# A change to a kernel

A Trainium2 kernel in Tile. Each change is traced through the code before it is run; then its result is given, and at the end why.

## The inputs

From the reference program:

~~~python
D_MODEL = 1024
BATCH = 1
SEQ = 512
DEPTH = 2
N_A_LAYERS = DEPTH // 2
N_B_LAYERS = DEPTH - N_A_LAYERS
HEAD_DIM = 64
N_HEADS = D_MODEL // (2 * HEAD_DIM)
D_FF = 2816
CONV_WIDTH = 3
Q_BLOCK = 128
NORM_EPS = 1e-6
kernel_name = "yoco_shortconv_diffattn_macaron"
_drawn_inputs = setup_inputs
def setup_inputs(seed: int = 0) -> dict:
    key = jax.random.key(seed)
    ks = jax.random.split(key, 16)
    D = D_MODEL
    nrm = lambda k, shape, fan_in: jax.random.normal(k, shape, jnp.float32) * fan_in ** -0.5
    x = jax.random.normal(ks[0], (BATCH, SEQ, D), jnp.float32)
    ffn_w_gu = nrm(ks[1], (DEPTH, 2, D, 2 * D_FF), D)
    ffn_w_down = nrm(ks[2], (DEPTH, 2, D_FF, D), D_FF)
    norm_g = 1.0 + 0.05 * jax.random.normal(ks[3], (DEPTH, 6, D), jnp.float32)
    conv_w_in = nrm(ks[4], (N_A_LAYERS, D, 3 * D), D)
    conv_k = nrm(ks[5], (N_A_LAYERS, CONV_WIDTH, D), CONV_WIDTH)
    conv_w_out = nrm(ks[6], (N_A_LAYERS, D, D), D)
    kv_norm_g = 1.0 + 0.05 * jax.random.normal(ks[7], (D,), jnp.float32)
    w_kv = nrm(ks[8], (D, 2 * D), D)
    attn_w_q = nrm(ks[9], (N_B_LAYERS, D, D), D)
    attn_lambda = 0.1 * jax.random.normal(ks[10], (N_B_LAYERS, 4, HEAD_DIM), jnp.float32)
    attn_subln_g = 1.0 + 0.05 * jax.random.normal(ks[11], (N_B_LAYERS, 2 * HEAD_DIM), jnp.float32)
    attn_w_o = nrm(ks[12], (N_B_LAYERS, D, D), D)
    return {"x": x, "ffn_w_gu": ffn_w_gu, "ffn_w_down": ffn_w_down, "norm_g": norm_g,
            "conv_w_in": conv_w_in, "conv_k": conv_k, "conv_w_out": conv_w_out,
            "kv_norm_g": kv_norm_g, "w_kv": w_kv, "attn_w_q": attn_w_q,
            "attn_lambda": attn_lambda, "attn_subln_g": attn_subln_g, "attn_w_o": attn_w_o}
def setup_inputs(seed=0):
    import zlib
    import numpy as np
    out = dict(_drawn_inputs(seed))
    spreads = {}
    factors = {}
    for name, (base, spread) in spreads.items():
        noise = np.random.default_rng([zlib.crc32(name.encode()), seed]).standard_normal(out[name].shape)
        drawn = base * np.exp(spread * noise) if base else spread * noise
        out[name] = __import__('jax').numpy.asarray(drawn.astype(out[name].dtype))
    for name, factor in factors.items():
        out[name] = (out[name] * factor).astype(out[name].dtype)
    return out
~~~

## The kernel

This version passes the check below.

~~~python
import math
from contextlib import ExitStack
import concourse.bass as bass
import concourse.tile as tile
from concourse import mybir
from concourse._compat import with_exitstack
from concourse.masks import make_identity
F32 = mybir.dt.float32
F32R = mybir.dt.float32r
BF16 = mybir.dt.bfloat16
I32 = mybir.dt.int32
AF = mybir.ActivationFunctionType
ALU = mybir.AluOpType
ET = mybir.EngineType
PSUM = bass.MemoryType.PSUM
DRAM = bass.MemoryType.DRAM
P = 128
D = 1024
S = 512
NT = S // P
KT = D // P
NF = 2816 // P
NH = 8
HD = 64
EPS = 1e-6
LAMBDA_INIT = 0.8 - 0.6 * math.exp(-0.3 * 1)
MASKED = 1e36
NHALF = 8
NWHOLE = 3
PLAIN = 4
LEFT = slice(0, 256)
RIGHT = slice(256, 512)
TAIL = 6
STAG = 3
CHAIN = 8.5
CHAIN_GAP = 5.0
FIRST = slice(0, 256)
SECOND = slice(256, 512)
ALL = slice(0, 512)
class Ahead:
    def __init__(self, make, bufs, count=None):
        self.make, self.bufs, self.count = make, bufs, count
        self.items, self.closed = [], set()
    def pump(self, upto=None):
        while self.count is None or len(self.items) < self.count:
            i = len(self.items)
            if upto is not None and i > upto:
                return
            if i >= self.bufs and (i - self.bufs) not in self.closed:
                return
            self.items.append(self.make(i))
    def get(self, i):
        self.pump(i if i >= len(self.items) else -1)
        return self.items[i]
    def done(self, i):
        self.closed.add(i)
        self.items[i] = None
        self.pump()
class Slots:
    def __init__(self, cap):
        self.cap, self.given = cap, []
    def free(self, n):
        i = len(self.given) - self.cap
        return all(self.given[j] for j in range(max(i, 0), max(i + n, 0)))
    def take(self):
        self.given.append(False)
        return len(self.given) - 1
    def give(self, i):
        self.given[i] = True
class Later:
    def __init__(self):
        self.now, self.queue = 0.0, []
    def tick(self, dt):
        self.now += dt
        while self.queue and self.queue[0][0] <= self.now:
            self.queue.pop(0)[1]()
    def add(self, delay, gap, fn):
        due = self.now + delay
        if self.queue:
            due = max(due, self.queue[-1][0] + gap)
        self.queue.append((due, fn))
    def keep(self, n):
        while len(self.queue) > n:
            self.queue.pop(0)[1]()
@with_exitstack
def trunk(ctx, tc, x, gu, dn, norm_g, cin, ck, cout, kvg, wk, wv, wq, lamp, subg, wo, out):
    nc = tc.nc
    const = ctx.enter_context(tc.tile_pool(name="const", bufs=1))
    small = ctx.enter_context(tc.tile_pool(name="small", bufs=1))
    hpool = ctx.enter_context(tc.tile_pool(name="hpool", bufs=1))
    xpool = ctx.enter_context(tc.tile_pool(name="xpool", bufs=1))
    wpool = ctx.enter_context(tc.tile_pool(name="wpool", bufs=1))
    work = ctx.enter_context(tc.tile_pool(name="work", bufs=1))
    psum = ctx.enter_context(tc.tile_pool(name="psum", bufs=1, space=PSUM))
    dram = ctx.enter_context(tc.tile_pool(name="dram", bufs=1, space=DRAM))
    later = Later()
    def acc_tile(name):
        return psum.tile([P, 2, 512], F32, tag="acc", bufs=3, name=name)
    def tp_tile(name):
        return psum.tile([P, 2, 512], F32, tag="tp", bufs=1, name=name)
    def col_pairs(ap):
        return [ap[i].rearrange("p u k c -> p u (k c)") for i in range(ap.shape[0])]
    def row_pairs(ap):
        v = ap.rearrange("(n u p) d -> n p u d", u=2, p=P)
        return [v[i] for i in range(v.shape[0])]
    half_slots, whole_slots = Slots(NHALF), Slots(NWHOLE)
    pairs, entries, index = [], [], {}
    def load_pair(i):
        raw = wpool.tile([P, 2, D], F32, tag="raw", bufs=2, name="raw")
        if i == 0:
            for u in range(2):
                nc.sync.dma_start(raw[:, u, :], pairs[i][:, u, :])
        else:
            nc.sync.dma_start(raw, pairs[i])
        return raw
    raws = Ahead(load_pair, 2)
    def half_tile():
        return wpool.tile([P, 2, 512], F32R, tag="wf", bufs=NHALF, name="wf"), (half_slots, half_slots.take())
    def whole_tile():
        return wpool.tile([P, 2, 2, 512], F32R, tag="wt", bufs=NWHOLE, name="wt"), (whole_slots, whole_slots.take())
    class Unit:
        def __init__(self, pair, u, whole):
            self.pair, self.u, self.whole = pair, u, whole
        def free(self):
            return whole_slots.free(1) if self.whole else half_slots.free(2)
        def make(self):
            raw = raws.get(self.pair)[:, self.u, :]
            if self.whole:
                w, slot = whole_tile()
                split(w[:, :, 0, :], w[:, :, 1, :], raw.rearrange("p (a b) -> p a b", a=2))
                self.halves, self.slots = [(w[:, a, 0, :], w[:, a, 1, :]) for a in range(2)], [slot]
            else:
                got = [half_tile() for _ in range(2)]
                self.slots = [slot for _, slot in got]
                self.halves = [(w[:, 0, :], w[:, 1, :]) for w, _ in got]
                for a, (hi, lo) in enumerate(self.halves):
                    nc.scalar.activation(hi, raw[:, a * 512:(a + 1) * 512], AF.Copy)
                for a, (hi, lo) in enumerate(self.halves):
                    nc.vector.tensor_tensor(lo, raw[:, a * 512:(a + 1) * 512], hi.bitcast(F32), ALU.subtract)
            if self.u:
                raws.done(self.pair)
        def first(self):
            got = [half_tile() for _ in range(2)]
            self.slots, self.halves = [slot for _, slot in got], [(w[:, 0, :], w[:, 1, :]) for w, _ in got]
            raw = raws.get(self.pair)[:, self.u, :]
            def low(a):
                hi, lo = self.halves[a]
                nc.vector.tensor_tensor(lo, raw[:, a * 512:(a + 1) * 512], hi.bitcast(F32), ALU.subtract)
            for a, (hi, lo) in enumerate(self.halves):
                nc.scalar.activation(hi, raw[:, a * 512:(a + 1) * 512], AF.Copy)
            return low
        def ready(self):
            pass
    class Sum:
        pending = []
        psum = None
        def __init__(self, pair, form, aside=False):
            self.pair, self.form, self.aside = pair, form, aside
        def free(self):
            return half_slots.free(1)
        def make(self):
            raw = raws.get(self.pair)
            a11, a12, a21, a22 = (raw[:, u, h * 512:(h + 1) * 512] for u in range(2) for h in range(2))
            w, slot = half_tile()
            hi, lo = w[:, 0, :], w[:, 1, :]
            self.halves, self.slots = [(hi, lo)], [slot]
            plain = {"a11": a11, "a12": a12, "a22": a22}.get(self.form)
            if plain is not None:
                nc.scalar.activation(hi, plain, AF.Copy)
                nc.gpsimd.tensor_tensor(lo, plain, hi.bitcast(F32), ALU.subtract)
                Sum.flush()
            else:
                if self.form == "s2":
                    Sum.psum = work.tile([P, 2, 512], F32, tag="gpost", bufs=1, name="sums") if self.aside \
                        else tp_tile("sums")
                s0, s1 = Sum.psum[:, 0, :], Sum.psum[:, 1, :]
                if self.form == "s2":
                    nc.vector.tensor_tensor(s0, a21, a22, ALU.add)
                    nc.vector.tensor_tensor(s1, s0, a11, ALU.subtract)
                    src = s1
                elif self.form == "s1":
                    src = s0
                elif self.form == "s3":
                    Sum.flush()
                    nc.vector.tensor_tensor(s0, a11, a21, ALU.subtract)
                    src = s0
                else:
                    Sum.flush()
                    nc.vector.tensor_tensor(s1, a12, s1, ALU.subtract)
                    src = s1
                nc.scalar.activation(hi, src, AF.Copy)
                Sum.flush()
                Sum.pending.append((self, lambda: nc.vector.tensor_tensor(lo, src, hi.bitcast(F32), ALU.subtract)))
            if self.form == FORMS[-1]:
                raws.done(self.pair)
        @staticmethod
        def flush():
            while Sum.pending:
                Sum.pending.pop(0)[1]()
        def ready(self):
            if any(e is self for e, _ in Sum.pending):
                Sum.flush()
    FORMS = ("a11", "s2", "s1", "s3", "a12", "s4", "a22")
    def add_units(key, srcs, kind):
        for j, src in enumerate(srcs):
            pairs.append(src)
            for u in range(2):
                index[key, 2 * j + u] = len(entries)
                entries.append(Unit(len(pairs) - 1, u, kind(2 * j + u)))
    def add_sums(key, f, src):
        pairs.append(src)
        for form in FORMS:
            index[key, f, form] = len(entries)
            entries.append(Sum(len(pairs) - 1, form, key == "gu10" and f == 0))
    def turns(at):
        return lambda j: (j + at) % 7 >= 4
    def add_gu(key, ap, first_whole, plain=PLAIN):
        srcs = col_pairs(ap)
        add_units(key, srcs[:plain], lambda j: first_whole <= j < first_whole + NWHOLE)
        for f in range(plain, NF):
            add_sums(key, f, srcs[f])
    add_gu("gu00", gu[0, 0], 1)
    add_units("dn00", row_pairs(dn[0, 0]), turns(0))
    add_units("cin", col_pairs(cin), turns(3))
    add_units("cout", row_pairs(cout), turns(3 + 24))
    add_gu("gu01", gu[0, 1], 1)
    add_units("dn01", row_pairs(dn[0, 1]), turns(0))
    add_units("k", col_pairs(wk), turns(3))
    add_units("v", row_pairs(wv), lambda j: j < NWHOLE)
    add_gu("gu10", gu[1, 0], 0, plain=0)
    add_units("dn10", row_pairs(dn[1, 0]), turns(0))
    add_units("q", col_pairs(wq), turns(3))
    add_units("wo", row_pairs(wo), turns(3 + KT))
    add_gu("gu11", gu[1, 1], 0)
    add_units("dn11", row_pairs(dn[1, 1]), turns(0))
    raws.count = len(pairs)
    class Weights:
        made = 0
        def pump(self, upto=None):
            while self.made < len(entries) and entries[self.made].free():
                if upto is not None and self.made > upto:
                    return
                self.made += 1
                entries[self.made - 1].make()
        def first(self):
            self.made = 1
            return entries[0].first()
        def get(self, *key):
            i = index[key]
            if i >= self.made:
                self.pump(i)
            assert i < self.made, key
            entries[i].ready()
            return entries[i].halves
        def done(self, *key):
            give(entries[index[key]].slots)
    def give(slots):
        for ring, i in slots:
            ring.give(i)
        weights.pump()
    weights = Weights()
    def proj(o, key, u, xk, cols, ks=range(KT), spread=False):
        w = weights.get(key, u)
        n = cols.stop - cols.start
        order = [(k, a, b) for k in ks for a, b in ((0, 0), (0, 1), (1, 0))]
        if spread:
            order = [(k, 0, 0) for k in ks] + [(k, 1, 0) for k in ks[:4]] + [(k, 0, 1) for k in ks] + \
                    [(k, 1, 0) for k in ks[4:]]
        for j, (k, a, b) in enumerate(order):
            c = slice(k % 4 * P, (k % 4 + 1) * P)
            nc.tensor.matmul(o[:, cols], w[k // 4][a][:, c], xk(k)[b][:, cols],
                             start=((k, a, b) == (0, 0, 0)), stop=((k, a) == (KT - 1, 1)))
            if j % 3 == 2:
                later.tick(3 * 0.21 * n / 512)
    def close(*key):
        weights.done(*key)
    def product(o, key, xk, first, last):
        hi, lo = weights.get(*key)[0]
        for k in range(4):
            c = slice(k * P, (k + 1) * P)
            xh, xl = xk(k)
            for a, b in ((hi, xh), (hi, xl), (lo, xh)):
                nc.tensor.matmul(o, a[:, c], b, start=(first and k == 0 and b is xh and a is hi),
                                 stop=(last and k == 3 and a is lo), skip_group_check=True)
            later.tick(3 * 0.21 * 256 / 512)
    def two_then_two(nf, tail, stag):
        seq = [(f, t) for f in range(nf - tail) for t in range(NT)]
        for g in ((0, 1), (2, 3)):
            seq += [(f, t) for f in range(nf - tail, nf - stag) for t in g]
            for t in g:
                seq += [(f, t) for f in range(nf - stag, nf)] + [(None, t)]
        return seq
    def down(key, seq, parts, finish, tp_token=0, bufs=3, after=lambda f: None):
        first, last, used = {}, {}, {}
        for n, (f, t) in enumerate(seq):
            if f is not None:
                first.setdefault(t, f)
                last[t], used[f] = f, n
        items, item_of, end_of = [], {}, {}
        open_items = {}
        for n, (f, t) in enumerate(seq):
            if f is None:
                continue
            it = open_items.get(f)
            if it is None or (bufs < NH and n - end_of[it] > 8):
                it = open_items[f] = len(items)
                items.append((f, []))
            items[it][1].append(t)
            item_of[n], end_of[it] = it, n
        ring = Ahead(lambda i: parts(items[i][0], items[i][1]), bufs, len(items))
        y = {}
        for n, (f, t) in enumerate(seq):
            if f is None:
                finish(t, y[t])
                continue
            if t not in y:
                if t >= 2:
                    later.keep(0)
                y[t] = tp_tile("y") if t == tp_token else acc_tile("y")
            w = weights.get(key, f)
            ph, pl = ring.get(item_of[n])(t)
            for a, b in ((ph, 0), (ph, 1), (pl, 0)):
                for c in range(2):
                    nc.tensor.matmul(y[t][:, c, :], a, w[c][b],
                                     start=(f == first[t] and a is ph and b == 0),
                                     stop=(f == last[t] and a is pl))
            later.tick(6 * 0.216)
            if end_of[item_of[n]] == n:
                ring.done(item_of[n])
            if used[f] == n:
                close(key, f)
                after(f)
    ident = const.tile([P, P], F32, name="ident")
    make_identity(nc, ident)
    mhalf = const.tile([P, 1], F32, name="mhalf")
    spacer = small.tile([P, 16], F32, name="spacer")
    nc.gpsimd.memset(spacer, 0.0)
    nc.gpsimd.memset(mhalf, -0.5)
    lp = const.tile([P, 4, HD], F32, name="lp")
    le = const.tile([P, 2], F32, name="le")
    sg = const.tile([P, P], F32, name="sg")
    nlam = const.tile([P, 1], F32, name="nlam")
    dist = const.tile([P, S], F32, name="dist")
    def lambda_constants():
        tc.keep_in_program_order(nc.sync.dma_start(lp, lamp.partition_broadcast(P)))
        tc.keep_in_program_order(nc.sync.dma_start(sg, subg.partition_broadcast(P)))
        lj = work.tile([P, HD], F32, tag="junk", bufs=1, name="lj")
        for j in range(2):
            nc.vector.tensor_tensor_reduce(out=lj, in0=lp[:, 2 * j, :], in1=lp[:, 2 * j + 1, :], op0=ALU.mult,
                                           op1=ALU.add, scale=1.0, scalar=0.0, accum_out=le[:, j:j + 1])
        nc.scalar.activation(le, le, AF.Exp)
        nc.vector.tensor_tensor(nlam, le[:, 1:2], le[:, 0:1], ALU.subtract)
        nc.vector.tensor_scalar(nlam, nlam, -LAMBDA_INIT, None, ALU.add)
        tc.keep_in_program_order(nc.vector.tensor_scalar(sg, sg, 1.0 - LAMBDA_INIT, None, ALU.mult))
    def distances():
        dist_i = work.tile([P, S], I32, tag="tmp", bufs=2, name="dist_i")
        nc.gpsimd.iota(dist_i, pattern=[[-1, S]], base=S - P, channel_multiplier=1)
        nc.vector.tensor_copy(dist, dist_i)
        nc.gpsimd.affine_select(out=dist, in_=dist, pattern=[[-1, S]], compare_op=ALU.is_ge, fill=MASKED,
                                base=S - P, channel_multiplier=1)
    h = [hpool.tile([P, D], F32, name=f"h{t}") for t in range(NT)]
    def bcast(row, tag):
        g = work.tile([P, D], F32, tag=tag, bufs=1, name=tag)
        tc.keep_in_program_order(nc.sync.dma_start(g, row.partition_broadcast(P)))
        return g
    def rstd(src, n, half=False, scale=1.0):
        junk = work.tile([P, D], BF16, tag="junk", bufs=1, name="junk")
        ss = small.tile([P, 1], F32, tag="ss", bufs=4, name="ss")
        nc.scalar.activation(junk[:, :n], src, AF.Square, scale=scale, accum_out=ss)
        m = 4.0 if half else 1.0
        b = small.tile([P, 1], F32, tag="rb", bufs=4, name="rb")
        nc.gpsimd.tensor_scalar(b, ss, m / n, m * EPS, ALU.mult, ALU.add)
        r = small.tile([P, 1], F32, tag="rs", bufs=4, name="rs")
        nc.gpsimd.tensor_tensor(r, b, mhalf, ALU.pow)
        return r
    def post_norm(t, y, g, half):
        yv = y.rearrange("p a b -> p (a b)")
        with tc.high_priority():
            r = rstd(yv, D, half)
            tmp = work.tile([P, D], F32, tag="tmp", bufs=2, name="tmp")
            nc.vector.tensor_tensor(tmp, yv, g, ALU.mult)
            nc.vector.scalar_tensor_tensor(h[t], tmp, r, h[t], ALU.mult, ALU.add)
    x_hi = xpool.tile([P, KT, S], F32R, name="x_hi")
    x_lo = xpool.tile([P, KT, S], F32R, name="x_lo")
    def new_xT():
        return x_hi, x_lo
    def split(hi, lo, src):
        nc.scalar.activation(hi, src, AF.Copy)
        nc.vector.tensor_tensor(lo, src, hi.bitcast(F32), ALU.subtract)
    def to_xT(xT):
        return lambda ps, cols: split(xT[0][:, :, cols], xT[1][:, :, cols], ps)
    def pre_norm(t, targets, delay, ps_tile=tp_tile):
        with tc.high_priority():
            r = rstd(h[t], D)
        for g, put in targets:
            with tc.high_priority():
                xn = work.tile([P, D], F32, tag="tmp", bufs=2, name="xn")
                nc.vector.tensor_tensor(xn, h[t], g, ALU.mult)
                nc.vector.tensor_scalar(xn, xn, r, None, ALU.mult)
            def transposes(xn=xn, put=put):
                ps = ps_tile("xps").rearrange("p a (b c) -> p (a b) c", c=P)
                for k in range(KT):
                    nc.tensor.transpose(ps[:, k, :], xn[:, k * P:(k + 1) * P], ident)
                with tc.high_priority():
                    put(ps, slice(t * P, (t + 1) * P))
            later.add(delay, CHAIN_GAP, transposes)
    def by_halves(jobs, n):
        later.keep(2)
        for j in jobs[:n]:
            j(FIRST)
        later.keep(0)
        for j in jobs[:n]:
            j(SECOND)
        for j in jobs[n:]:
            j(ALL)
    def xk_of(xT):
        return lambda k: (xT[0][:, k, :], xT[1][:, k, :])
    def raw_blocks(pool):
        blocks = {}
        def place(f):
            if f // KT not in blocks:
                blocks[f // KT] = pool.tile([P, KT, S], F32, tag="praw", bufs=3, name="praw")
            return blocks[f // KT][:, f % KT, :]
        return place
    def raw_parts(pool, praws):
        def parts(f, toks):
            a, n = toks[0] * P, len(toks) * P
            ps = pool.tile([P, 2, S], F32R, tag="pair", bufs=3, name="psp")
            split(ps[:, 0, :n], ps[:, 1, :n], praws[f][:, a:a + n])
            def at(t):
                c = slice(t * P - a, (t + 1) * P - a)
                return ps[:, 0, c], ps[:, 1, c]
            return at
        return parts
    class RightFactors:
        def __init__(self, pool, xT, place=None):
            self.hi, self.lo = xT
            self.x = place or pool.tile([P, KT, S], F32, tag="praw", bufs=3, name="xr")
            for k in range(0, KT, 2):
                nc.gpsimd.tensor_tensor(self.x[:, k:k + 2, :], self.hi[:, k:k + 2, :].bitcast(F32),
                                        self.lo[:, k:k + 2, :].bitcast(F32), ALU.add)
            self.b11, self.b12, self.b21, self.b22 = (self.x[:, 4 * h:4 * h + 4, t] for h in range(2)
                                                      for t in (LEFT, RIGHT))
            self.t, self.slots = {}, {}
        def keep(self, name, src):
            w, self.slots[name] = whole_tile()
            w = w.rearrange("p a b (c d) -> p a (b c) d", d=256)
            split(w[:, 0, :, :], w[:, 1, :, :], src)
            self.t[name] = lambda k: (w[:, 0, k, :], w[:, 1, k, :])
        def one_three(self):
            self.s = work.tile([P, 4, 256], F32, tag="tmp", bufs=2, name="t1")
            nc.vector.tensor_tensor(self.s, self.b12, self.b11, ALU.subtract)
            self.keep("t1", self.s)
            s = work.tile([P, 4, 256], F32, tag="tmp", bufs=2, name="t3")
            nc.vector.tensor_tensor(s, self.b22, self.b12, ALU.subtract)
            self.keep("t3", s)
        def two(self):
            nc.vector.tensor_tensor(self.s, self.b22, self.s, ALU.subtract)
            self.keep("t2", self.s)
            nc.vector.tensor_tensor(self.s, self.b21, self.s, ALU.subtract)
        def four(self):
            split(self.hi[:, 0:4, RIGHT], self.lo[:, 0:4, RIGHT], self.s)
            quarter = lambda h, t: lambda k: (self.hi[:, 4 * h + k, t], self.lo[:, 4 * h + k, t])
            self.t.update(t4=quarter(0, RIGHT), b11=quarter(0, LEFT), b21=quarter(1, LEFT), b22=quarter(1, RIGHT))
        def done(self, name):
            give([self.slots[name]])
    def ffn(pool, l, i, xT, finish, halves=True, right=None):
        key = f"{l}{i}"
        plain = 0 if right else PLAIN
        praws = [None] * NF
        place = raw_blocks(pool)
        tiles = {}
        def job(f, cols):
            if f not in tiles:
                tiles[f] = acc_tile("gu")
            ps = tiles[f]
            for s in range(2):
                proj(ps[:, s, :], "gu" + key, 2 * f + s, xk_of(xT), cols,
                     spread=(key == "00" and f == 0 and cols == FIRST))
                if cols.stop == S:
                    close("gu" + key, 2 * f + s)
            if cols.stop == S:
                sil = pool.tile([P, 2, S], F32, tag="pair", bufs=3, name="sil")[:, 0, :]
                nc.scalar.activation(sil, ps[:, 0, :], AF.Silu)
                praws[f] = place(f)
                nc.vector.tensor_tensor(praws[f], sil, ps[:, 1, :], ALU.mult)
        def seven(f, e):
            if e == 0:
                tiles["abc"] = [acc_tile(n) for n in "abc"]
            a, b, c = (t[:, e, LEFT] for t in tiles["abc"])
            tmp = work.tile([P, 4, 256], F32, tag="tmp", bufs=2, name="u")
            u1, u2, u3, g2 = (tmp[:, n, :] for n in range(4))
            su = pool.tile([P, 2, S], F32, tag="pair", bufs=3, name="su")
            def step(o, form, factor, first, last, then):
                product(o, ("gu" + key, f, form), right.t[factor], first, last)
                then()
                if f == NF - 1 and factor in right.slots:
                    right.done(factor)
                close("gu" + key, f, form)
            def after6():
                nc.vector.tensor_tensor(u2, b, u1, ALU.add)
            def after7():
                nc.vector.tensor_tensor(u3, b, u1, ALU.add)
                nc.vector.tensor_tensor(su[:, 1, RIGHT], c, u3, ALU.add)
            def after3():
                nc.vector.tensor_tensor(g2, c, u2, ALU.add)
                nc.scalar.activation(su[:, 0, RIGHT], g2, AF.Silu)
            def after4():
                nc.vector.tensor_tensor(su[:, 1, LEFT], b, u1, ALU.add)
                praws[f] = place(f)
                nc.gpsimd.tensor_tensor(praws[f], su[:, 0, :], su[:, 1, :], ALU.mult)
            step(a, "a11", "b11", True, True, lambda: nc.scalar.activation(u1, a, AF.Copy))
            step(b, "s2", "t2", True, True, after6)
            step(c, "s1", "t1", True, True, lambda: None)
            step(b, "s3", "t3", False, True, after7)
            step(a, "a12", "b21", False, True, lambda: nc.scalar.activation(su[:, 0, LEFT], a, AF.Silu))
            step(c, "s4", "b22", False, True, after3)
            step(b, "a22", "t4", False, True, after4)
        if halves:
            later.keep(2)
            for f in range(3):
                job(f, FIRST)
            later.keep(0)
            right = RightFactors(pool, xT)
        for f in range(plain):
            job(f, SECOND if halves and f < 3 else ALL)
            if f == 1:
                right.one_three()
            if f == 2:
                right.two()
        if plain:
            right.four()
        with tc.manual_schedule(engines={ET.DVE, ET.Activation, ET.Pool}):
            for f in range(plain, NF):
                seven(f, (f - plain) % 2)
        g_post = bcast(norm_g[l, 1 if i == 0 else 5], "gpost")
        st = finish()
        down("dn" + key, two_then_two(NF, TAIL, STAG), raw_parts(pool, praws), lambda t, y: st(t, y, g_post, True))
    def conv(pool, xT, finish):
        taps = const.tile([P, KT, 3], F32, name="taps")
        tc.keep_in_program_order(nc.sync.dma_start(taps, ck))
        lambda_constants()
        praws = [None] * KT
        place, place_u = raw_blocks(pool), raw_blocks(pool)
        tiles = {}
        def job_cz(ch):
            def go(cols):
                if ch not in tiles:
                    tiles[ch] = acc_tile("cz")
                ps = tiles[ch]
                for s in range(2):
                    proj(ps[:, s, :], "cin", 3 * ch + s, xk_of(xT), cols)
                    if cols.stop == S:
                        close("cin", 3 * ch + s)
                if cols.stop == S:
                    c = pool.tile([P, 2, S], F32, tag="pair", bufs=3, name="c")[:, 0, :]
                    nc.scalar.activation(c, ps[:, 0, :], AF.Copy)
                    u = place_u(ch)
                    nc.vector.tensor_tensor(u, c, ps[:, 1, :], ALU.mult)
                    cv = place(ch)
                    nc.vector.tensor_scalar(cv, u, taps[:, ch, 2:3], None, ALU.mult)
                    for sh in (1, 2):
                        nc.vector.scalar_tensor_tensor(cv[:, sh:], u[:, :S - sh], taps[:, ch, 2 - sh:3 - sh],
                                                       cv[:, sh:], ALU.mult, ALU.add)
                    praws[ch] = cv
            return go
        def job_b(ch):
            def go(cols):
                if (ch, "b") not in tiles:
                    tiles[ch, "b"] = acc_tile("b")
                ps = tiles[ch, "b"][:, 0, :]
                proj(ps, "cin", 3 * ch + 2, xk_of(xT), cols)
                if cols.stop == S:
                    close("cin", 3 * ch + 2)
                    nc.vector.tensor_tensor(praws[ch], praws[ch], ps, ALU.mult)
            return go
        jobs = []
        for ch in range(KT):
            jobs += [job_cz(ch), job_b(ch)]
        by_halves(jobs, 3)
        g_post = bcast(norm_g[0, 3], "gpost")
        st = finish()
        down("cout", two_then_two(KT, TAIL, STAG), raw_parts(pool, praws), lambda t, y: st(t, y, g_post, False))
    holder = {}
    def next_xT(row, make=new_xT, tp_token=0):
        def finish():
            g = bcast(row, "gpre")
            holder["xT"] = make()
            targets = [(g, to_xT(holder["xT"]))]
            def go(t, y, g_post, half):
                post_norm(t, y, g_post, half)
                pre_norm(t, targets, CHAIN, acc_tile if t < 2 and tp_token == 3 else tp_tile)
            return go
        return finish
    def store():
        def go(t, y, g_post, half):
            post_norm(t, y, g_post, half)
            nc.sync.dma_start(out[t * P:(t + 1) * P, :], h[t])
        return go
    kscr = dram.tile([NH, P, 2, S], F32, name="kscr")
    vscr = dram.tile([NT, P, D], F32, name="vscr")
    def kv_xT(pool):
        return tuple(pool.tile([P, KT, S], F32R, tag="praw", bufs=3, name="xkv") for _ in range(2))
    def shared_kv(pool, xkv):
        tiles = {}
        place = pool.tile([P, KT, S], F32, tag="praw", bufs=3, name="xr")
        def job(hd):
            def go(cols):
                pr = hd // 2
                if pr not in tiles:
                    tiles[pr] = acc_tile("kps")
                ps = tiles[pr][:, hd % 2, :]
                proj(ps, "k", hd, xk_of(xkv), cols)
                if cols.stop == S:
                    close("k", hd)
                    if hd % 2:
                        kk = place[:, hd - 1:hd + 1, :].bitcast(F32R)
                    else:
                        kk = pool.tile([P, 2, S], F32R, tag="pair", bufs=3, name="kk")
                    split(kk[:, 0, :], kk[:, 1, :], ps)
                    nc.gpsimd.dma_start(kscr[hd], kk.bitcast(F32))
            return go
        by_halves([job(hd) for hd in range(6)], 6)
        distances()
        g = bcast(norm_g[1, 0], "gpre")
        holder["xT"] = new_xT()
        for t in range(NT):
            if t % 2 == 0:
                job(6 + t // 2)(ALL)
                later.keep(0)
            pre_norm(t, [(g, to_xT(holder["xT"]))], CHAIN)
        later.keep(0)
        holder["right"] = right = RightFactors(pool, holder["xT"], place)
        made = iter((right.one_three, right.two, right.four))
        def parts(f, toks):
            def at(t):
                c = slice(t * P, (t + 1) * P)
                return xkv[0][:, f, c], xkv[1][:, f, c]
            return at
        def used(f):
            if f >= NWHOLE - 1:
                for fn in made:
                    fn()
                    break
        def finish(t, y):
            vs = place[:, 2 * t:2 * t + 2, :]
            nc.scalar.activation(vs[:, 0, :], y[:, 0, :], AF.Copy)
            nc.vector.tensor_copy(vs[:, 1, :], y[:, 1, :])
            nc.gpsimd.dma_start(vscr[t].rearrange("p (a b) -> p a b", a=2), vs)
        down("v", two_then_two(KT, 1, 1), parts, finish, after=used)
    def attention(xT, finish):
        with tc.tile_pool(name="att", bufs=1, reuse_waits="tile") as pool:
            tiles, qs, ks, vs = {}, {}, {}, {}
            early = 5
            def q_tile(hd):
                if hd >= early:
                    return spare
                if hd // 2 not in tiles:
                    tiles[hd // 2] = acc_tile("qps")
                return tiles[hd // 2][:, hd % 2, :]
            def q_done(hd):
                close("q", hd)
                ps = q_tile(hd)
                q = pool.tile([P, 2, S], F32R, tag="q", bufs=early, name="q")
                nc.scalar.activation(q[:, 0, :], ps, AF.Copy, scale=-HD ** -0.5)
                nc.vector.scalar_tensor_tensor(q[:, 1, :], ps, -HD ** -0.5, q[:, 0, :].bitcast(F32),
                                               ALU.mult, ALU.subtract)
                qs[hd] = q
            def q_job(hd):
                def go(cols):
                    proj(q_tile(hd), "q", hd, xk_of(xT), cols)
                    if cols.stop == S:
                        q_done(hd)
                return go
            def load_k(hd):
                kt = pool.tile([P, 2, S], F32R, tag="k", bufs=2, name="k")
                nc.sync.dma_start(kt.bitcast(F32), kscr[hd])
                bias = pool.tile([P, S], F32, tag="bias", bufs=2, name="bias")
                nc.gpsimd.tensor_scalar(bias, dist, 2.0 ** -(hd + 1), 0.0, ALU.mult, ALU.add)
                ks[hd] = kt, bias
            def load_v(hd):
                vs[hd] = pool.tile([P, NT, P], F32, tag="v", bufs=2, name="v")
                nc.sync.dma_start(vs[hd], vscr[:, :, hd * P:(hd + 1) * P].rearrange("t p e -> p t e"))
            load_k(0)
            by_halves([q_job(hd) for hd in range(early)], early)
            tp, misc = tp_tile("att_ps"), acc_tile("att_ps2")
            trs, av, spare = (tp[:, 0, :], misc[:, 1, :]), tp[:, 1, :], misc[:, 0, :]
            on, oT = {}, {}
            steps = [(hd, i) for hd in range(NH) for i in range(NT)]
            st = [{} for _ in steps]
            def scores(n):
                hd, i = steps[n]
                kt = ks[hd][0]
                rows, nn = slice(i * P, (i + 1) * P), max((i + 1) * P, 256)
                ps = acc_tile("sc")
                for c in range(2):
                    part = slice(c * HD, (c + 1) * HD)
                    for j, (a, b) in enumerate(((0, 0), (0, 1), (1, 0))):
                        nc.tensor.matmul(ps[:, c, :nn], qs[hd][part, a, rows], kt[part, b, :nn],
                                         start=(j == 0), stop=(j == 2))
                st[n]["ps"] = ps
            def biased(n):
                hd, i = steps[n]
                w = (i + 1) * P
                s = pool.tile([P, 2, S], F32, tag="s", bufs=2, name="s") if n % 2 else \
                    work.tile([P, 2, S], F32, tag="tmp", bufs=2, name="s")
                m = small.tile([P, 2], F32, tag="m", bufs=4, name="m")
                for c in range(2):
                    nc.vector.tensor_tensor_reduce(out=s[:, c, :w], in0=ks[hd][1][:, S - w:], in1=st[n]["ps"][:, c, :w],
                                                   op0=ALU.add, op1=ALU.min, scale=1.0, scalar=3e38,
                                                   accum_out=m[:, c:c + 1])
                st[n]["s"], st[n]["m"] = s, m
            def exps(n):
                w = (steps[n][1] + 1) * P
                s, m = st[n]["s"], st[n]["m"]
                z = small.tile([P, 2], F32, tag="z", bufs=4, name="z")
                for c in range(2):
                    nc.scalar.activation(s[:, c, :w], s[:, c, :w], AF.Exp, bias=m[:, c:c + 1], scale=-1.0,
                                         accum_out=z[:, c:c + 1])
                st[n]["z"] = z
            def combined(n):
                w = (steps[n][1] + 1) * P
                s, z = st[n]["s"], st[n]["z"]
                r = small.tile([P, 2], F32, tag="r", bufs=8, name="r")
                nc.vector.reciprocal(r, z)
                gm = small.tile([P, 1], F32, tag="gm", bufs=4, name="gm")
                nc.vector.scalar_tensor_tensor(gm, z[:, 0:1], r[:, 1:2], nlam, ALU.mult, ALU.mult)
                a = pool.tile([P, S], F32, tag="a", bufs=4, name="a")
                nc.vector.scalar_tensor_tensor(a[:, :w], s[:, 1, :w], gm, s[:, 0, :w], ALU.mult, ALU.add)
                st[n]["a"], st[n]["r"] = a, r
            def transposed(n):
                w, tr = (steps[n][1] + 1) * P, trs[n % 2]
                for j in range(w // P):
                    c = slice(j * P, (j + 1) * P)
                    nc.tensor.transpose(tr[:, c], st[n]["a"][:, c], ident)
                at = pool.tile([P, S], F32, tag="at", bufs=3, name="at")
                nc.scalar.activation(at[:, :w], tr[:, :w], AF.Copy)
                st[n]["at"] = at
            def values(n):
                hd, i = steps[n]
                o = av[:, i * P:(i + 1) * P]
                for j in range(i + 1):
                    nc.tensor.matmul(o, st[n]["at"][:, j * P:(j + 1) * P], vs[hd][:, j, :],
                                     start=(j == 0), stop=(j == i))
                r0 = st[n]["r"][:, 0:1]
                rr = small.tile([P, 1], F32, tag="rr", bufs=4, name="rr")
                nc.gpsimd.tensor_tensor(rr, rstd(o, P, scale=r0), r0, ALU.mult)
                st[n]["rs"] = rr
            def normed(n):
                hd, i = steps[n]
                if hd not in on:
                    on[hd] = pool.tile([P, S], F32, tag="on", bufs=3, name="on")
                nc.vector.scalar_tensor_tensor(on[hd][:, i * P:(i + 1) * P], av[:, i * P:(i + 1) * P],
                                               st[n]["rs"], sg, ALU.mult, ALU.mult)
                st[n].clear()
            def o_transposes(hd):
                if "t" not in oT:
                    oT["t"] = new_xT()
                hi, lo = oT["t"]
                for i in range(NT):
                    nc.tensor.transpose(spare[:, i * P:(i + 1) * P], on[hd][:, i * P:(i + 1) * P], ident)
                split(hi[:, hd, :], lo[:, hd, :], spare)
            N = len(steps)
            L_COMB = 1
            OT_AT = (12, 13, 17, 21, 25, 29)
            def iteration(n):
                ok = lambda d: 0 <= n - d < N
                if ok(L_COMB):
                    combined(n - L_COMB)
                if ok(L_COMB + 1):
                    transposed(n - L_COMB - 1)
                if ok(L_COMB + 2):
                    values(n - L_COMB - 2)
                if ok(0):
                    scores(n)
                    biased(n)
                    exps(n)
                if ok(L_COMB + 3):
                    normed(n - L_COMB - 3)
            for n in range(N):
                hd, i = steps[n]
                if i == 0:
                    if hd + 1 < NH:
                        load_k(hd + 1)
                    load_v(hd)
                iteration(n)
                nq = early + hd
                if nq < NH:
                    proj(q_tile(nq), "q", nq, xk_of(xT), ALL, range(2 * i, 2 * i + 2))
                    if i == NT - 1:
                        q_done(nq)
                if n in OT_AT:
                    o_transposes(OT_AT.index(n))
            for n in range(N, N + L_COMB + 4):
                later.add(0.0, 2.6, lambda n=n: iteration(n))
                if n == N:
                    later.add(0.0, 0.0, lambda: o_transposes(NH - 2))
            later.add(0.0, 2.6, lambda: o_transposes(NH - 1))
            g_post = bcast(norm_g[1, 3], "gpost")
            st_next = finish()
            def parts(f, toks):
                def at(t):
                    c = slice(t * P, (t + 1) * P)
                    hi, lo = oT["t"]
                    return hi[:, f, c], lo[:, f, c]
                return at
            seq = [(f, t) for f in range(6) for t in (0, 1)] + [(f, t) for f in (0, 1) for t in (2, 3)]
            for t in (0, 1):
                seq += [(f, t) for f in (6, 7)] + [(None, t)]
            seq += [(f, t) for f in range(2, 6) for t in (2, 3)]
            for t in (2, 3):
                seq += [(f, t) for f in (6, 7)] + [(None, t)]
            down("wo", seq, parts, lambda t, y: st_next(t, y, g_post, False), tp_token=3, bufs=NH)
    def idle_products(n):
        for _ in range(n):
            nc.tensor.matmul(idle[:, 0, :P], ident, ident, start=True, stop=True)
    with tc.manual_schedule():
        for t in range(2):
            nc.sync.dma_start(h[t], x[t * P:(t + 1) * P, :])
        g0 = work.tile([P, D], F32, tag="gpre", bufs=1, name="g0")
        nc.sync.dma_start(g0, norm_g[0, 0].partition_broadcast(P))
        raws.pump()
        for t in range(2, NT):
            nc.sync.dma_start(h[t], x[t * P:(t + 1) * P, :])
        holder["xT"] = new_xT()
        first = [(g0, to_xT(holder["xT"]))]
        idle = acc_tile("idle")
        idle_products(24)
        r = [rstd(h[t], D) for t in (0, 1)]
        places = []
        for t in (0, 1):
            xn = work.tile([P, D], F32, tag="tmp", bufs=2, name="xn")
            nc.vector.scalar_tensor_tensor(xn, h[t], r[t], g0, ALU.mult, ALU.mult)
            ps = (acc_tile if t else tp_tile)("xps").rearrange("p a (b c) -> p (a b) c", c=P)
            for k in range(KT):
                nc.tensor.transpose(ps[:, k, :], xn[:, k * P:(k + 1) * P], ident)
            places.append((ps, slice(t * P, (t + 1) * P)))
        idle_products(5)
        low = weights.first()
        hi, lo = holder["xT"]
        for ps, cols in places:
            nc.scalar.activation(hi[:, :, cols], ps, AF.Copy)
        low(0)
        for ps, cols in places:
            nc.vector.tensor_tensor(lo[:, :, cols], ps, hi[:, :, cols].bitcast(F32), ALU.subtract)
        low(1)
        weights.pump(1)
        weights.pump(2)
        for t in (2, 3):
            pre_norm(t, first, 6.0)
            weights.pump(3)
    with tc.tile_pool(name="big0", bufs=1, reuse_waits="tile") as pool:
        ffn(pool, 0, 0, holder["xT"], next_xT(norm_g[0, 2]))
        conv(pool, holder["xT"], next_xT(norm_g[0, 4]))
        ffn(pool, 0, 1, holder["xT"], next_xT(kvg, lambda: kv_xT(pool)))
        shared_kv(pool, holder["xT"])
        ffn(pool, 1, 0, holder["xT"], next_xT(norm_g[1, 2]), halves=False, right=holder["right"])
    attention(holder["xT"], next_xT(norm_g[1, 4], tp_token=3))
    with tc.tile_pool(name="big1", bufs=1, reuse_waits="tile") as pool:
        ffn(pool, 1, 1, holder["xT"], store)
def _col(w):
    import numpy as np
    n = w.shape[1] // P
    return np.ascontiguousarray(w.reshape(KT, P, n // 2, 2, P).transpose(2, 1, 3, 0, 4))
def kernel(**inputs):
    import numpy as np
    import concourse.bacc as bacc
    from concourse.bass_utils import run_bass_kernel_spmd
    v = {k: np.asarray(a) for k, a in inputs.items()}
    x = np.ascontiguousarray(v["x"].reshape(S, D))
    w = v["ffn_w_gu"]
    F = NF * P
    gu = np.empty((2, 2, NF, P, 2, KT, P), w.dtype)
    for l in range(2):
        for i in range(2):
            for s in range(2):
                part = w[l, i][:, s * F:(s + 1) * F].reshape(KT, P, NF, P)
                gu[l, i, :, :, s] = part.transpose(2, 1, 0, 3)
    ci = v["conv_w_in"][0]
    order = []
    for ch in range(KT):
        order += [D + ch * P, 2 * D + ch * P, ch * P]
    cin = _col(np.concatenate([ci[:, o:o + P] for o in order], axis=1))
    ck = np.ascontiguousarray(v["conv_k"][0].reshape(3, KT, P).transpose(2, 1, 0))
    wkv = v["w_kv"]
    arrays = {
        "x": x,
        "gu": gu,
        "dn": np.ascontiguousarray(v["ffn_w_down"]),
        "norm_g": np.ascontiguousarray(v["norm_g"]),
        "cin": cin,
        "ck": ck,
        "cout": np.ascontiguousarray(v["conv_w_out"][0]),
        "kvg": np.ascontiguousarray(v["kv_norm_g"]),
        "wk": _col(wkv[:, :D]),
        "wv": np.ascontiguousarray(wkv[:, D:]),
        "wq": _col(v["attn_w_q"][0]),
        "lamp": np.ascontiguousarray(v["attn_lambda"][0]),
        "subg": np.ascontiguousarray(v["attn_subln_g"][0]),
        "wo": np.ascontiguousarray(v["attn_w_o"][0]),
    }
    nc = bacc.Bacc("TRN2", target_bir_lowering=False, num_devices=1)
    args = {}
    for name, a in arrays.items():
        args[name] = nc.dram_tensor(name, a.shape, mybir.dt.from_np(a.dtype), kind="ExternalInput").ap()
    out = nc.dram_tensor("out", (S, D), F32, kind="ExternalOutput").ap()
    with tile.TileContext(nc) as tc:
        if True:
            trunk(tc, out=out, **args)
    r = run_bass_kernel_spmd(nc, [arrays], core_ids=[0])
    return r.results[0]["out"].reshape(1, S, D)
~~~

## The check

Each version is built for the chip and then run in the instruction-level simulator with its race detector on. The run must end, and the outputs must be finite and agree with the reference within bounds. A version can fail by a data race, a semaphore race, a deadlock, NaN or inf, wrong values, a read of memory that it has not written, or a refusal by the build. The simulator fills memory that was never written with NaN and refuses most reads of bytes that still belong to an earlier tile. Tile gives a tile its slot at its first write; tiles of one tag take their slots in the order in which the code first writes them, while other ready work may be reordered; a deadlock over slots is found when the kernel is built.

## Change 1, to the kernel above

~~~diff
--- before.py
+++ after.py
@@ -223,7 +223,7 @@
     add_units("dn00", row_pairs(dn[0, 0]), turns(0))
     add_units("cin", col_pairs(cin), turns(3))
     add_units("cout", row_pairs(cout), turns(3 + 24))
-    add_gu("gu01", gu[0, 1], 1)
+    add_gu("gu01", gu[0, 1], 0, plain=3)
     add_units("dn01", row_pairs(dn[0, 1]), turns(0))
     add_units("k", col_pairs(wk), turns(3))
     add_units("v", row_pairs(wv), lambda j: j < NWHOLE)
@@ -231,7 +231,7 @@
     add_units("dn10", row_pairs(dn[1, 0]), turns(0))
     add_units("q", col_pairs(wq), turns(3))
     add_units("wo", row_pairs(wo), turns(3 + KT))
-    add_gu("gu11", gu[1, 1], 0)
+    add_gu("gu11", gu[1, 1], 0, plain=3)
     add_units("dn11", row_pairs(dn[1, 1]), turns(0))
     raws.count = len(pairs)
     class Weights:
@@ -384,9 +384,9 @@
     x_lo = xpool.tile([P, KT, S], F32R, name="x_lo")
     def new_xT():
         return x_hi, x_lo
-    def split(hi, lo, src):
+    def split(hi, lo, src, low=nc.vector):
         nc.scalar.activation(hi, src, AF.Copy)
-        nc.vector.tensor_tensor(lo, src, hi.bitcast(F32), ALU.subtract)
+        low.tensor_tensor(lo, src, hi.bitcast(F32), ALU.subtract)
     def to_xT(xT):
         return lambda ps, cols: split(xT[0][:, :, cols], xT[1][:, :, cols], ps)
     def pre_norm(t, targets, delay, ps_tile=tp_tile):
@@ -436,16 +436,17 @@
         def __init__(self, pool, xT, place=None):
             self.hi, self.lo = xT
             self.x = place or pool.tile([P, KT, S], F32, tag="praw", bufs=3, name="xr")
-            for k in range(0, KT, 2):
-                nc.gpsimd.tensor_tensor(self.x[:, k:k + 2, :], self.hi[:, k:k + 2, :].bitcast(F32),
-                                        self.lo[:, k:k + 2, :].bitcast(F32), ALU.add)
+            for t in (LEFT, RIGHT):
+                for k in range(0, KT, 4):
+                    nc.gpsimd.tensor_tensor(self.x[:, k:k + 4, t], self.hi[:, k:k + 4, t].bitcast(F32),
+                                            self.lo[:, k:k + 4, t].bitcast(F32), ALU.add)
             self.b11, self.b12, self.b21, self.b22 = (self.x[:, 4 * h:4 * h + 4, t] for h in range(2)
                                                       for t in (LEFT, RIGHT))
             self.t, self.slots = {}, {}
-        def keep(self, name, src):
+        def keep(self, name, src, low=nc.vector):
             w, self.slots[name] = whole_tile()
             w = w.rearrange("p a b (c d) -> p a (b c) d", d=256)
-            split(w[:, 0, :, :], w[:, 1, :, :], src)
+            split(w[:, 0, :, :], w[:, 1, :, :], src, low)
             self.t[name] = lambda k: (w[:, 0, k, :], w[:, 1, k, :])
         def one_three(self):
             self.s = work.tile([P, 4, 256], F32, tag="tmp", bufs=2, name="t1")
@@ -453,20 +454,20 @@
             self.keep("t1", self.s)
             s = work.tile([P, 4, 256], F32, tag="tmp", bufs=2, name="t3")
             nc.vector.tensor_tensor(s, self.b22, self.b12, ALU.subtract)
-            self.keep("t3", s)
+            self.keep("t3", s, nc.gpsimd)
         def two(self):
             nc.vector.tensor_tensor(self.s, self.b22, self.s, ALU.subtract)
             self.keep("t2", self.s)
             nc.vector.tensor_tensor(self.s, self.b21, self.s, ALU.subtract)
         def four(self):
-            split(self.hi[:, 0:4, RIGHT], self.lo[:, 0:4, RIGHT], self.s)
+            split(self.hi[:, 0:4, RIGHT], self.lo[:, 0:4, RIGHT], self.s, nc.gpsimd)
             quarter = lambda h, t: lambda k: (self.hi[:, 4 * h + k, t], self.lo[:, 4 * h + k, t])
             self.t.update(t4=quarter(0, RIGHT), b11=quarter(0, LEFT), b21=quarter(1, LEFT), b22=quarter(1, RIGHT))
         def done(self, name):
             give([self.slots[name]])
     def ffn(pool, l, i, xT, finish, halves=True, right=None):
         key = f"{l}{i}"
-        plain = 0 if right else PLAIN
+        plain = 0 if right else PLAIN if key == "00" else 3
         praws = [None] * NF
         place = raw_blocks(pool)
         tiles = {}
@@ -524,9 +525,9 @@
             right = RightFactors(pool, xT)
         for f in range(plain):
             job(f, SECOND if halves and f < 3 else ALL)
-            if f == 1:
+            if f == plain - 3:
                 right.one_three()
-            if f == 2:
+            if f == plain - 2:
                 right.two()
         if plain:
             right.four()
~~~

### Trace

1. The diff, in order.
 - `add_gu("gu01", …, 0, plain=3)`: units 0..5 only, whole ones 0, 1, 2. The seven-product sums now start at f = 3. Tags `wt`, `wf`, `raw`, and the `tp` tile of `Sum`.
 - `add_gu("gu11", …, 0, plain=3)`: the same shortening; the whole units stay 0, 1, 2.
 - `split(..., low=nc.vector)`: the engine of the low half becomes a choice.
 - `RightFactors.__init__`: 4 Pool adds of [P, 4, 256], LEFT before RIGHT, in place of 4 of [P, 2, 512].
 - `keep(..., low)`, with `t3` and `four()` computing the low half on Pool.
 - `ffn`: without `right`, `plain` is 4 for "00", otherwise 3. `one_three` comes at f = plain-3, `two` at plain-2.

2. Pool operands. `keep("t3", s, nc.gpsimd)` reads `s`, an SBUF `work` tile, and `hi` in `wt`, also SBUF. `four()` reads `self.s` and writes `self.lo[:, 0:4, RIGHT]`, again SBUF. The Trainium skill (PSUM page) bars GpSimd from PSUM; the callers whose source is PSUM (`to_xT`, `kk`, `spare`) keep the default `nc.vector`. All Pool operands are legal.

3. Coverage of the sum x = hi + lo. Two column halves times k in {0, 4} with width 4 give all 8 k and 512 columns. `b11..b22` are covered exactly.

4. Timing of `one_three` and `two`. For "00", plain = 4 gives f = 1 and f = 2, as before. For "01" it is f = 0 and f = 1. Do whole slots exist there? Job 0 SECOND closes units 0 and 1, both whole, so `t1` and `t3` get two slots. Job 1 closes unit 2, whole, so `t2` gets the third. Can a weight take one between? The next whole entry is dn01 unit 4, behind 19*7 sums. The whole ring closes correctly.

5. Does `four()` overwrite x_hi[:, 0:4, RIGHT] too soon? It is called after the plain loop in code, and the plain matmuls that read those bytes precede it, so the tracked dependency orders it. `self.x` is computed earlier in code from the same bytes. No fault there.

6. Half slots at the boundary from cout to gu01. The cout kinds are (j+27)%7 >= 4: j=0 whole, 1..4 half, 5, 6, 7 whole. Count half slots from cout unit 1: cout 1..4 take indices 0..7. gu01 units 0..2 take none, units 3, 4, 5 take 8..13. Then `a11` of f = 3 takes 14 and `s2` takes 15. With cap 8, index 15 needs only index 7 given, which is cout unit 4. `s1` is index 16 and needs index 8, that is gu01 unit 3.

7. When does the pump reach `s2`? gu01 units 0, 1, 2 need the whole slots of cout 5, 6, 7 (cap 3). In `two_then_two(8, 6, 3)` the last uses of f = 5, 6, 7 are at t = 3, just before `(None, 3)`. So `close("cout", 7)` lets unit 2 be made, then 3, 4, 5, `a11` and `s2` in one `weights.pump()`. Units 0..4 of cout closed earlier (f = 2..4 with t = 3). Are raws available? Pair 3 needs pair 1 closed, done by unit 3's `raws.done`. So `s2` is made before `finish(3, …)`.

8. What does `s2` hold? The `aside` flag is `key == "gu10" and f == 0`, false here. So `Sum.psum = tp_tile("sums")`, tag `tp`, bufs=1. It is written by the adds of `s2` and is read or rewritten later by `s1`, `s3` and `s4`. Its slot is released only after `s4`'s low subtraction.

9. Who else needs `tp` in that interval? At `close("cout", 7)` the queue `later` holds the transposes of token 2: `finish(2)` came three ticks of 1.3 earlier, about 3.9, below CHAIN = 8.5. Tokens 0 and 1 were flushed by `later.keep(0)` when y[2] began. Token 3's transposes are added after. `next_xT(norm_g[0, 4])` has tp_token 0, so both use `tp_tile("xps")`. They are issued during the FIRST jobs of ffn "01" or at its `later.keep(0)`. Their first write in `tp` therefore comes after "sums" in code order.

10. Can `s4` run first? `s1` needs wf index 16, freed by unit 3, whose last matmul is in `job(1, SECOND)`. `s3` and `s4` come behind it and need indices 17 (unit 3) and 19 (unit 4), with `a12` taking 18. Unit 3's SECOND matmuls read `x_hi`/`x_lo` columns 256..511, which `to_xT` writes from the "xps" tiles of tokens 2 and 3. Even in code order `s1` appears only after that close.

11. The cycle: xps(2) waits for the release of "sums"; "sums" waits for `s4`; `s4` waits for wf slots of units 3 and 4; those wait for the SECOND products; those wait for xps(2) and xps(3). Could another buffer serve? `tp` has one, and nothing reorders two first writes of one tag.

12. Test of the count against the version before. There gu01 had unit 0 half at 8, 9, units 4, 5 at 10..13, unit 6 at 14, 15, and unit 7 needed index 8, closed only in job 0 SECOND. So `s2` could not be reached before the transposes had been issued. Removing units 6 and 7 removes exactly that guard. The `gpost` route of gu10, which has no plain units, keeps its early sums out of `tp`.

13. ffn "11" has the same shape: units 3..5 use six half slots, leaving two for `a11` and `s2`, so `s2` may come before the last transposes there as well. It lies later in the kernel.

14. Weighing. The Pool operands, the coverage and the whole ring hold. The early `s2` follows from slot counts rather than from timing, so the `tp` cycle at the start of ffn "01" is met on every schedule. The forecast is a deadlock over slots, found when the kernel is built.

Verdict before the run: it deadlocks (chance of passing: 5 in 100).

### Result

The version deadlocked.

~~~text
DeadlockException: Deadlock detected!
Tile xps_5159 (needed by I-5160, InstMatmult from kernel.py::403) is waiting for a slot of tag 'tp' of pool 'psum' (bufs=1); all of that tag's slots are held by sums_5089.
Tile wf_5397 (needed by I-5398, InstActivation from kernel.py::191) is waiting for a slot of tag 'wf' (without tag= or offset=, a tile's tag is its name) of pool 'wpool' (bufs=8); all of that tag's slots are held by wf_5063, wf_5064, wf_5071, wf_5072, wf_5077, wf_5078, wf_5085, wf_5088.
Tile raw_5471 (needed by I-5472, InstDMACopy from kernel.py::114) is waiting for a slot of tag 'raw' (without tag= or offset=, a tile's tag is its name) of pool 'wpool' (bufs=2); all of that tag's slots are held by raw_5069, raw_5083.
Tile a_5483 (needed by I-5488, InstMatmult from kernel.py::283) is waiting for a slot of tag 'acc' of pool 'psum' (bufs=3); all of that tag's slots are held by gu_5113, gu_5173, gu_5233.
If the tiles on a line above must be live at the same time, raise bufs= for their tag or give some of them another tag.
  line 908, in kernel: with tile.TileContext(nc) as tc:
~~~

## Trying a fix

Steps 7 to 11 found it: xps_5159 waits for tag 'tp' (bufs=1), held by sums_5089, and wf_5397 waits for the eight held 'wf' slots. Step 13 names the same slip in gu11. The first sums of both need another tile; the existing `aside` route supplies it.

~~~diff
--- before.py
+++ after.py
@@ -212,5 +212,5 @@
         for form in FORMS:
             index[key, f, form] = len(entries)
-            entries.append(Sum(len(pairs) - 1, form, key == "gu10" and f == 0))
+            entries.append(Sum(len(pairs) - 1, form, (key, f) in (("gu10", 0), ("gu01", 3), ("gu11", 3))))
     def turns(at):
         return lambda j: (j + at) % 7 >= 4
~~~

The early sums leave `tp` to the last transposes. They now wait in `gpost` for the previous `g_post`, last read by `post_norm(3)`, which needs neither these sums nor a later weight. The tile has the same 4 KiB per partition. The sums of f = 4 need unit 5 closed at index 13, after `later.keep(0)`. The main risk is an order over `gpost` or a second deadlock behind the first; the counts speak against both. Chance of passing: 85 in 100.

The patched version passed the check.

The pass shows that `sums` in `gpost`, behind the last read of `g_post`, closes no cycle in the build, and that the kept Pool splits and `plain=3` stand together. It does not show that gu11 needed its entry, and the patched version was not run on a chip. The patch cures the fault. It gives up freedom for the early adds, which now wait for `post_norm(3)`. The literal 3 must follow any later change of `plain`.

## Why change 1 failed

A single-slot tag passes on only when its holder is released, and tiles of one tag are first written in code order; the check's text and the message give this. Before the change half units 0, 4, 5 and 6 filled the `wf` ring. Unit 7 then waited for unit 0, closed in `job(0, SECOND)` after `later.keep(0)`, so `s2` came behind the transposes.

On a chip. The build stops while the instructions are being ordered, so no program exists and nothing reaches a chip.

The trace in hindsight. The forecast was right, and steps 6 to 11 decided it. One reason in step 9 is false: `y[2]` begins at the third entry of `two_then_two(8, 6, 3)`, before `finish(0, ...)`, so its `later.keep(0)` cannot flush tokens 0 and 1. Ticks run their transposes: these fall due 8.5 and 13.5 after `finish(0)`, and `finish(2)` comes twelve ticks of 1.296, or 15.55, after it. The conclusion that only token 2's transposes are queued at `close("cout", 7)` stands. Step 12's guard is exact, with unit 7 at 16 and 17 needing 8 and 9.

Step 13 left its second fault at "may". By count the failing version meets it in gu11 too: wo units 3..6 are half, unit 7 is whole, and token 2's chain is only two ticks old at `close("wo", 7)`. The build stopped at the first fault, and the patched version moves both tiles at once, so no run showed this one alone.

To carry over. When a change shortens a run of prefetched entries, recount how far the prefetch now reaches. If it now reaches an entry that takes a slot of a shared tag, look for users of that tag that are still deferred and that the entry overtakes. Each of them must be written first, or a slot must be able to come free for it without its own work being done.
